# A change to a kernel

A Trainium2 kernel in raw Bass. Each change is traced through the code before it is run; then its result is given, and at the end why.

## The inputs

From the reference program:

~~~python
D_MODEL = 1024
BATCH = 1
SEQ = 512
DEPTH = 2
HEAD_DIM = 64
D_CONV = 512
D_LRU = 512
N_CONV_GROUPS = D_CONV // HEAD_DIM
N_LRU_HEADS = D_LRU // HEAD_DIM
D_MIX = D_CONV + D_LRU
D_IN = 3 * D_CONV + 2 * D_LRU
CONV_A_WIDTH = 3
CONV_B_WIDTH = 4
LRU_C = 8.0
D_FF = 3072
N_EXPERTS = 8
TOP_K = 2
D_FF_EXPERT = 3584
MOE_BLOCK = 128
N_DENSE = (DEPTH + 1) // 2
N_MOE = DEPTH // 2
EPS = 1e-6
kernel_name = "hymba_conv_rglru_moe_trunk"
_drawn_inputs = setup_inputs
def setup_inputs(seed: int = 0) -> dict:
    key = jax.random.key(seed)
    ks = jax.random.split(key, 24)
    f32 = jnp.float32
    def nrm(k, shape, fan_in):
        return jax.random.normal(k, shape, f32) * (fan_in ** -0.5)
    def gain(k, shape):
        return 1.0 + 0.05 * jax.random.normal(k, shape, f32)
    def small(k, shape):
        return 0.02 * jax.random.normal(k, shape, f32)
    u = jax.random.uniform(ks[10], (DEPTH, D_LRU), f32, 0.9, 0.999)
    s_root = u ** (1.0 / LRU_C)
    lam = jnp.log(s_root) - jnp.log1p(-s_root)
    return {
        "x": jax.random.normal(ks[0], (BATCH, SEQ, D_MODEL), f32),
        "norm_mix_g": gain(ks[1], (DEPTH, D_MODEL)),
        "w_in": nrm(ks[2], (DEPTH, D_MODEL, D_IN), D_MODEL),
        "conv_a_w": nrm(ks[3], (DEPTH, CONV_A_WIDTH, D_CONV), CONV_A_WIDTH),
        "conv_a_b": small(ks[4], (DEPTH, D_CONV)),
        "conv_b_w": nrm(ks[5], (DEPTH, CONV_B_WIDTH, D_LRU), CONV_B_WIDTH),
        "conv_b_b": small(ks[6], (DEPTH, D_LRU)),
        "lru_w_r": nrm(ks[7], (DEPTH, N_LRU_HEADS, HEAD_DIM, HEAD_DIM), HEAD_DIM),
        "lru_b_r": small(ks[8], (DEPTH, D_LRU)),
        "lru_w_i": nrm(ks[9], (DEPTH, N_LRU_HEADS, HEAD_DIM, HEAD_DIM), HEAD_DIM),
        "lru_b_i": small(ks[11], (DEPTH, D_LRU)),
        "lru_lambda": lam,
        "mix_out_g": gain(ks[12], (DEPTH, D_MIX)),
        "w_out": nrm(ks[13], (DEPTH, D_MIX, D_MODEL), D_MIX),
        "norm_ffn_g": gain(ks[14], (DEPTH, D_MODEL)),
        "ffn_w1": nrm(ks[15], (N_DENSE, D_MODEL, D_FF), D_MODEL),
        "ffn_w3": nrm(ks[16], (N_DENSE, D_MODEL, D_FF), D_MODEL),
        "ffn_w2": nrm(ks[17], (N_DENSE, D_FF, D_MODEL), D_FF),
        "router_w": nrm(ks[18], (N_MOE, D_MODEL, N_EXPERTS), D_MODEL),
        "expert_w1": nrm(ks[19], (N_MOE, N_EXPERTS, D_MODEL, D_FF_EXPERT), D_MODEL),
        "expert_w3": nrm(ks[20], (N_MOE, N_EXPERTS, D_MODEL, D_FF_EXPERT), D_MODEL),
        "expert_w2": nrm(ks[21], (N_MOE, N_EXPERTS, D_FF_EXPERT, D_MODEL), D_FF_EXPERT),
        "final_g": gain(ks[22], (D_MODEL,)),
    }
def setup_inputs(seed=0):
    import zlib
    import numpy as np
    out = dict(_drawn_inputs(seed))
    spreads = {}
    factors = {'lru_b_r': 4.31, 'lru_b_i': 5.647}
    for name, (base, spread) in spreads.items():
        noise = np.random.default_rng([zlib.crc32(name.encode()), seed]).standard_normal(out[name].shape)
        drawn = base * np.exp(spread * noise) if base else spread * noise
        out[name] = __import__('jax').numpy.asarray(drawn.astype(out[name].dtype))
    for name, factor in factors.items():
        out[name] = (out[name] * factor).astype(out[name].dtype)
    return out
~~~

## The kernel

This version passes the check below. Parts that the changes do not touch are left out, as marked.

~~~python
from contextlib import ExitStack
import concourse.bass as bass
from concourse import mybir
P = 128
F32 = mybir.dt.float32
F32R = mybir.dt.float32r
U32 = mybir.dt.uint32
I32 = mybir.dt.int32
ALU = mybir.AluOpType
ACT = mybir.ActivationFunctionType
AX = mybir.AxisListType.X
D = 1024
T = 512
KD = D // P
TB = T // P
# ... lines 16 to 18 left out
E = 8
EPS = 1e-6
RAW, CONV = 3, 6
UNIT = 2048
MIX_UNITS = 14
SECTIONS = (3, 4, 2, 0, 1)
OUT_ORDER = (0, 2, 3, 1)
FFN_G, MOE_G = 3072 // 256, 3584 // 256
# ... lines 27 to 32 stand in the diff
LEAD = 5
MORE = (2 * T - 1) // WIN
DEEP = (T - 1) // WIN
VIS = E + MORE + 1
# ... lines 37 to 39 left out
MOE_BASE = MIX1_BASE + MIX_UNITS
# ... lines 41 to 46 left out
def build_program(nc, x, norm_mix_g, w_in, conv_a_w, conv_a_b, conv_b_w, conv_b_b, lru_w_r, lru_b_r,
                  lru_w_i, lru_b_i, lru_lambda, mix_out_g, w_out, norm_ffn_g, ffn_w1, ffn_w3, ffn_w2,
                  router_w, expert_w1, expert_w3, expert_w2, final_g, out):
    with ExitStack() as ctx:
# ... lines 51 to 55 left out
        whi = sb("whi", [P, CONV, UNIT], F32R)
        wlo = sb("wlo", [P, CONV, UNIT], F32R)
        XN = sb("XN", [P, 2, KD, T], F32R)
        RES = sb("RES", [P, TB, D], F32)
        OV = sb("OV", [P, 8192], F32)
        hid = sb("hid", [P, 2, 2 * HALF], F32R)
        ident = sb("ident", [P, P], F32)
        tri = sb("tri", [P, P], F32)
        ones = sb("ones", [P, P], F32)
# ... lines 65 to 74 left out
        idx = sb("idx", [P, 2], U32)
        sizes = sb("sizes", [1, E], I32)
        table = sb("table", [1, 8], I32)
        PS = ctx.enter_context(nc.psum_tensor("PS", [P, 8, 512], F32))
# ... lines 79 to 90 left out
        XF = XN.rearrange("p a k n -> p (a k n)")
        XX = XF[:, 0:2 * KD * WIN].rearrange("p (a k n) -> p a k n", a=2, k=KD)
# ... lines 93 to 96 left out
        yt = OV[:, 4608:6656].rearrange("p (b n) -> p b n", b=2)
        c1c = OV[:, 0:2048].rearrange("p (b n) -> p b n", b=2)
        sA, hM = (OV[:, GROUP * i:GROUP * i + GROUP] for i in range(2))
# ... lines 100 to 105 stand in the diff
        m1, i1, m2, i2, gd, zero8 = (vec[:, a:b] for a, b in ((0, 4), (4, 8), (8, 12), (12, 16), (16, 20), (24, 32)))
        extra, cum, cumx, cbase = (rt[12][:, 8 * i:8 * i + 8] for i in range(4))
        pre = OV[:, 6848:6888]
        pos = OV[:, 6912:6952]
        lamw = OV[:, 6656:6784]
        LT = OV[:, 5632:6144]
        S0 = OV[:, 4608:4608 + TB * WIN].rearrange("p (b n) -> p b n", b=TB)
        slots, tokf = OV[:, 5376:5376 + WIN], OV[:, 5568:5568 + TB]
        praw = OV[:, 6784:6848].rearrange("p (k e) -> p k e", k=KD)
        e_T = PS[:, 2:4, :].rearrange("p a (k n) -> p (a k) n", n=P)
# ... lines 116 to 122 stand in the diff
          yout_done sq_done stat_done rt_done yn_done yhi_done ylo_done wout_done res_done
          w1_done w3_done w2_done c1_done s1_done sl_done c3_done s3_done hm_done hh_done hl_done
          hid_zero unit_used up_half a_free h_done T_ready hid_hi hid_ok w1_low w1_sum w1_silu w3_low w3_sum
          y_part y_evac gath_in gT_done ghi_done glo_done y_stored
          log_done log_sb log_T first_sel first_list gd_ok gate_exp sel_ok pos_done addr_ok list_zero zero_out list_out lists_in idx_ok turns sizes_ok table_ok
          fin0 fin1 fin2 fin3 fin_acc fin_ready out_done""".split()
# ... lines 129 to 163 left out
        def mix_gate(eng, l, i):
            if i >= CONV:
                eng.wait_ge(s["z_done"], 10 * l + i - CONV + 1)
            elif l > 0:
                for n in ("w1_done", "w3_done", "w2_done"):
                    eng.wait_ge(s[n], MOE_F)
        def group_gate(eng, part, f, df):
            eng.wait_ge(s[("w1_done", "w3_done", "w2_done")[part]], df + (f - 2))
        def unit_free(eng, du, n):
            eng.wait_ge(s["unit_used"], du + (n + 1))
# ... lines 174 to 184 stand in the diff
            with eng.Fori(0, MORE) as j:
                with eng.If(j < n_more):
                    visit(j + E, *args)
                with eng.Else():
                    eng.nop()
        block = ctx.enter_context(nc.Block())
        @block.sync
        def _(sp):
# ... lines 193 to 198 left out
            for b in range(TB):
                sp.dma_start(RES[:, b, :], x[0, b * P:(b + 1) * P, :]).then_inc(s[f"x{b}"], 16)
                if b == 1:
                    sp.dma_start(gB, norm_mix_g[0].partition_broadcast(P)).then_inc(s["gB0_in"], 16)
            def mixer_units(l):
                for i in range(10):
                    if l == 0 and i == 2:
                        for v, c in rows:
                            sp.dma_start(prow[c:c + v.shape[0], :], v).then_inc(s["prm_in"], 16)
                        sp.dma_start(praw, router_w[0].rearrange("(k p) e -> p k e", p=P)).then_inc(s["rw_in"], 16)
# ... lines 209 to 259 left out
        def _(act):
            act.wait_ge(s["small_ok"], 3)
# ... lines 262 to 264 left out
            act.sem_inc(s["a_free"], 1)
            def split(u0, du, q, halves=(0, 1)):
                r = u0 % RAW
                for h in halves:
                    act.wait_ge(s[f"raw{r}{h}"], q * 16 + 16 * (u0 // RAW + 1))
                    act.activation(whi[:, u0 % CONV, half(h)], raw[:, r, half(h)],
                                   ACT.Copy).then_inc(s["hi_done"], 1)
# ... lines 272 to 420 left out
            def x_split(i):
                act.wait_ge(s["gT_done"], i * 2 + 1)
                for b in range(2):
                    act.activation(XX[:, 0, 4 * b:4 * b + 4, 0:P], PS[:, b, :].rearrange("p (k n) -> p k n", n=P),
                                   ACT.Copy).then_inc(s["ghi_done"], 1)
            def x_split_ext(i):
                act.wait_ge(s["gT_done"], i * 2 + 2)
                act.activation(XX[:, 0, :, P:WIN], e_T[:, :, 0:EXT], ACT.Copy).then_inc(s["ghi_done"], 1)
# ... lines 429 to 433 left out
            def silu(i, g, n):
                act.wait_ge(s["unit_used"], i * UNITS + g * 6 + (CONV + n))
                act.wait_ge(s["h_done"], i * GROUPS + g + 1)
                act.activation(sA, PS[:, 0, :], ACT.Silu).then_inc(s["a_free"], 1)
            def hidden_hi(i, g, bk):
                act.wait_ge(s["T_ready"], i * GROUPS + g + 1)
                act.activation(hidH, PS[:, bk, :], ACT.Copy).then_inc(s["hid_hi"], 1)
            def low_columns(i, g, u, part):
                for p in range(2):
                    if p == 0:
                        act.wait_ge(s["up_half"], i * (2 * GROUPS) + g * 2 + (part + 1))
                    else:
                        act.wait_ge(s["unit_used"], i * UNITS + g * 6 + (CONV + u))
                    act.activation(low[:, pair(p), :], PS[:, pair(p), WIN:2 * WIN],
                                   ACT.Copy).then_inc(s[("w1_low", "w3_low")[part]], 1)
# ... lines 449 to 452 left out
            def heavy_hi(i, g, used):
                act.wait_ge(s["h_done"], i * GROUPS + g + 2)
                act.wait_ge(s["unit_used"], i * UNITS + g * 6 + (CONV + used))
                act.activation(hidH3, hv[:, :, 0:P], ACT.Copy)
                act.activation(hidE3[:, :, 0:EXT], hv[:, :, P:WIN], ACT.Copy).then_inc(s["hid_hi"], 1)
            def light(i):
                silu(i, 0, 2)
                m_split(i, 0, 5, 6, 7, 8)
                hidden_hi(i, 0, 1)
                with act.Fori(1, GROUPS - 1) as g:
                    silu(i, g, 0)
                    m_split(i, g, 3, 4, 5, 6)
                    hidden_hi(i, g, 2)
                    m_split(i, g, 7, 8)
                g = GROUPS - 1
                silu(i, g, 0)
                m_split(i, g, 3, 4, 5, 6)
                hidden_hi(i, g, 2)
                for n in ("w1_low", "w1_silu", "w3_low"):
                    act.sem_inc(s[n], 2 * GROUPS)
            def heavy(i):
                m_split(i, 0, 5, 6)
                low_columns(i, 0, 2, 0)
                heavy_silu(i, 0)
                m_split(i, 0, 7, 8)
                low_columns(i, 0, 4, 1)
                heavy_hi(i, 0, 0)
                with act.Fori(1, GROUPS - 1) as g:
                    m_split(i, g, 3, 4)
                    low_columns(i, g, 0, 0)
                    heavy_silu(i, g)
                    m_split(i, g, 5, 6)
                    low_columns(i, g, 2, 1)
                    m_split(i, g, 7, 8)
                    heavy_hi(i, g, 4)
                g = GROUPS - 1
                m_split(i, g, 3, 4)
                low_columns(i, g, 0, 0)
                heavy_silu(i, g)
                m_split(i, g, 5, 6)
# ... lines 493 to 499 stand in the diff
                    light(i)
                x_split(i + 1)
                x_split_ext(i + 1)
                m_split(i, GROUPS - 1, 7, 8, 9, 10)
                act.wait_ge(s["unit_used"], i * UNITS + (CONV + UNITS))
                act.wait_ge(s["y_stored"], i * 32 + 16)
                if ext:
                    act.activation(yt[0:EXT, 1, :].rearrange("p (a n) -> p a n", a=2), PS[64:64 + EXT, 6:8, :],
                                   ACT.Copy).then_inc(s["y_part"], 1)
                else:
                    act.sem_inc(s["y_part"], 1)
                act.activation(yt[:, 0, :].rearrange("p (a n) -> p a n", a=2), PS[:, 4:6, :],
                               ACT.Copy).then_inc(s["y_evac"], 1)
            for l in range(LAYERS):
# ... lines 514 to 523 left out
                if l == 0:
                    act.wait_ge(s["rw_in"], 16)
                    act.activation(RW[:, :, 0:E], praw, ACT.Copy).then_inc(s["rw_hi"], 1)
# ... lines 527 to 532 left out
                if l:
                    act.wait_ge(s["wout_done"], 2 * TB)
                    for a, b in ((0, TB - 1), (TB - 1, TB)):
                        act.wait_ge(s["log_done"], b)
                        act.activation(LT[0:E, a * P:b * P], PS[0:E, a // 3, a * P:b * P], ACT.Copy).then_inc(s["log_sb"], 1)
                    for i in range(2, LEAD):
                        split(nxt + i, 0, 0)
                if l == 0:
# ... lines 541 to 544 left out
                    for b in range(2):
                        act.wait_ge(s["y_evac"], b + 1)
# ... lines 547 to 553 left out
            x_split(0)
            x_split_ext(0)
            for t in range(4):
# ... lines 557 to 563 stand in the diff
        @block.vector
        def _(dve):
            for n in ("s1_done", "s3_done", "hm_done", "hl_done"):
                dve.sem_inc(s[n], F0)
            for n in ("h_done", "hid_ok"):
                dve.sem_inc(s[n], 1)
            steps = [0]
            def step(ins):
                steps[0] += 1
                ins.then_inc(s["step"], 1)
                dve.wait_ge(s["step"], steps[0])
            def split(u0, du, halves=(0, 1)):
                w = u0 % CONV
                for h in halves:
                    dve.wait_ge(s["hi_done"], du * 2 + (2 * u0 + h + 1))
                    dve.tensor_tensor(wlo[:, w, half(h)], raw[:, u0 % RAW, half(h)], whi[:, w, half(h)].bitcast(F32),
                                      ALU.subtract).then_inc(s["lo_done"], 1)
# ... lines 581 to 587 left out
            def x_lo(n):
                b = n % TB
                if n == 4 * TB - 1:
                    for h in range(2):
                        if h:
                            dve.wait_ge(s["xhi_done"], n + 1)
                        else:
                            dve.wait_ge(s["last_hi"], 1)
                        o = slice(4 * h, 4 * h + 4), slice(b * P, (b + 1) * P)
                        dve.tensor_tensor(XN[:, 1, o[0], o[1]], PS[:, 6 + h, :].rearrange("p (k n) -> p k n", n=P),
                                          XN[:, 0, o[0], o[1]].bitcast(F32),
                                          ALU.subtract).then_inc(s["xlo_done" if h else "last_lo"], 1)
# ... lines 600 to 609 left out
            def start_norm():
                mean(0)
                dve.wait_ge(s["gB0_in"], 16)
# ... lines 613 to 630 left out
            def last_block():
                b, n = TB - 1, 4 * TB - 1
                for h in range(2):
# ... lines 634 to 636 left out
                    else:
                        dve.wait_ge(s["last_wout"], 1)
                    dve.tensor_tensor(RES[:, b, c], RES[:, b, c], PS[:, 2 + h, :],
                                      ALU.add).then_inc(s["res_done" if h else "last_add"], 1)
# ... lines 641 to 794 left out
            def x_split(i):
                for b in range(2):
                    dve.wait_ge(s["ghi_done"], i * 3 + (b + 1))
                    k = slice(4 * b, 4 * b + 4)
                    dve.tensor_tensor(XX[:, 1, k, 0:P], PS[:, b, :].rearrange("p (k n) -> p k n", n=P),
                                      XX[:, 0, k, 0:P].bitcast(F32), ALU.subtract).then_inc(s["glo_done"], 1)
            def x_split_ext(i):
                dve.wait_ge(s["ghi_done"], i * 3 + 3)
                dve.tensor_tensor(XX[:, 1, :, P:WIN], e_T[:, :, 0:EXT], XX[:, 0, :, P:WIN].bitcast(F32),
                                  ALU.subtract).then_inc(s["glo_done"], 1)
# ... lines 805 to 809 left out
            def gated(i, g, n):
                t = i * GROUPS + g
                dve.wait_ge(s["unit_used"], i * UNITS + g * 6 + (CONV + n))
                dve.wait_ge(s["a_free"], t + 2)
                dve.tensor_tensor(hM, PS[:, 2, :], sA, ALU.mult).then_inc(s["h_done"], 1)
            def hidden_lo(i, g, bk):
                dve.wait_ge(s["hid_hi"], i * GROUPS + g + 1)
                dve.tensor_tensor(hidL, PS[:, bk, :], hidH.bitcast(F32), ALU.subtract).then_inc(s["hid_ok"], 1)
            def heavy_sum(i, g, part):
                for p in range(2):
                    dve.wait_ge(s[("w1_low", "w3_low")[part]], i * (2 * GROUPS) + g * 2 + (p + 1))
                    dve.tensor_tensor((up1, hv)[part][:, pair(p), :], PS[:, pair(p), 0:WIN], low[:, pair(p), :],
                                      ALU.add).then_inc(s[("w1_sum", "w3_sum")[part]], 1)
# ... lines 823 to 826 left out
            def heavy_lo(i, g):
                dve.wait_ge(s["hid_hi"], i * GROUPS + g + 1)
                dve.tensor_tensor(hidL3, hv[:, :, 0:P], hidH3.bitcast(F32), ALU.subtract)
                dve.tensor_tensor(hidE3[:, :, 64:64 + EXT], hv[:, :, P:WIN], hidE3[:, :, 0:EXT].bitcast(F32),
                                  ALU.subtract).then_inc(s["hid_ok"], 1)
            def light(i):
                m_split(i, 0, 5, 6)
                gated(i, 0, 4)
                m_split(i, 0, 7, 8)
                hidden_lo(i, 0, 1)
                with dve.Fori(1, GROUPS - 1) as g:
                    m_split(i, g, 3, 4)
                    gated(i, g, 2)
                    m_split(i, g, 5, 6)
                    hidden_lo(i, g, 2)
                    m_split(i, g, 7, 8)
                g = GROUPS - 1
                m_split(i, g, 3, 4)
                gated(i, g, 2)
                m_split(i, g, 5, 6)
                hidden_lo(i, g, 2)
                for n in ("w1_sum", "w3_sum"):
                    dve.sem_inc(s[n], 2 * GROUPS)
            def heavy(i):
                m_split(i, 0, 5, 6)
                heavy_sum(i, 0, 0)
                m_split(i, 0, 7, 8)
                heavy_sum(i, 0, 1)
                heavy_lo(i, 0)
                with dve.Fori(1, GROUPS - 1) as g:
                    m_split(i, g, 3, 4)
                    heavy_sum(i, g, 0)
                    m_split(i, g, 5, 6)
                    heavy_sum(i, g, 1)
                    m_split(i, g, 7, 8)
                    heavy_lo(i, g)
                g = GROUPS - 1
                m_split(i, g, 3, 4)
                heavy_sum(i, g, 0)
# ... lines 866 to 872 stand in the diff
                    light(i)
                x_split(i + 1)
                x_split_ext(i + 1)
                m_split(i, GROUPS - 1, 7, 8, 9, 10)
                dve.wait_ge(s["y_part"], i + 1)
                if ext:
                    dve.tensor_tensor(yt[0:EXT, 1, :].rearrange("p (a n) -> p a n", a=2), PS[0:EXT, 6:8, :],
                                      yt[0:EXT, 1, :].rearrange("p (a n) -> p a n", a=2),
                                      ALU.add).then_inc(s["y_evac"], 1)
                else:
                    dve.sem_inc(s["y_evac"], 1)
# ... lines 884 to 899 left out
            for l in range(LAYERS):
# ... lines 901 to 916 left out
                if l == 0:
                    for h in range(2):
                        with dve.Fori(0, FFN_G // 2 - h) as g:
                            hidden(FFN_BASE + 3 + h * 3 * FFN_G, g * 6, F0 + h * 2 * FFN_G, g * 4, HALF)
                        if h:
                            mean(2 * TB)
                            mean(2 * TB + 1)
                            dve.wait_ge(s["gB_in"], 32)
# ... lines 925 to 931 left out
                        for c in range(2):
                            r = RES[:, 2 * h + c, :].rearrange("p (a n) -> p a n", a=2)
                            dve.tensor_tensor(r, r, PS[:, 4 + 2 * c:6 + 2 * c, :],
                                              ALU.add).then_inc(s["y_evac"], 1)
            def each(v):
                return v.unsqueeze(2).broadcast_to([P, TB, E])
            def every(v):
                return v.unsqueeze(1).broadcast_to([P, TB, E])
            L = PS[:, 2, 0:TB * E].rearrange("p (b e) -> p b e", b=TB)
            eq, k1, L2, k2 = r3[2], r3[3], r3[4], r3[5]
            dve.wait_ge(s["log_T"], 1)
            dve.wait_ge(s["const_ok"], 4)
            def pick(v, m, i, mask):
                step(dve.tensor_reduce(m, v, AX, ALU.max))
                step(dve.tensor_tensor(eq, v, each(m), ALU.is_equal))
# ... lines 947 to 952 stand in the diff
            pick(L2, m2, i2, k2)
            sel0 = pre[:, 0:E]
            pre3 = pre.rearrange("p (b e) -> p b e", e=E)
            step(dve.tensor_tensor(r3[10], k1, k2, ALU.add))
            step(dve.memset(sel0, 0.0))
            for b in range(TB):
                ins = dve.tensor_tensor(pre3[:, b + 1, :], pre3[:, b, :], r3[10][:, b, :], ALU.add)
                if b < TB - 1:
                    step(ins)
            ins.then_inc(s["sel_ok"], 1)
# ... lines 963 to 984 stand in the diff
            step(dve.tensor_tensor_scan(cum, extra, zero8, 0.0, ALU.add, ALU.add))
            step(dve.tensor_tensor(cumx, cum, extra, ALU.subtract))
            step(dve.tensor_scalar(cumx, cumx, float(E - 1), None, ALU.add))
            step(dve.tensor_tensor(cbase, cumx, r3[15][:, 0, :], ALU.subtract))
            w1m = eq
            step(dve.tensor_scalar(w1m, rank, float(WIN), None, ALU.is_ge))
# ... lines 991 to 997 left out
            step(dve.scalar_tensor_tensor(ad, wn, float(VIS), ad, ALU.mult, ALU.add))
            for n, k in enumerate((k1, k2)):
                step(dve.tensor_tensor(eq, ad, k, ALU.mult))
                step(dve.tensor_reduce((i1, i2)[n], eq, AX, ALU.add))
                ins = dve.tensor_copy(addr[:, n, :], (i1, i2)[n])
# ... lines 1003 to 1008 stand in the diff
                step(dve.tensor_scalar(eq[:, 0, :], cum, float(j), None, ALU.is_le))
                step(dve.tensor_reduce(ev[:, j:j + 1], eq[:, 0, :], AX, ALU.add))
            step(dve.tensor_scalar(ev[:, 0:MORE + 1], ev[:, 0:MORE + 1], float(E - 1), None, ALU.min))
            step(dve.tensor_copy(ev[:, 7:8], cum[:, E - 1:E]))
            if MORE + 1 < 7:
                step(dve.memset(ev[:, MORE + 1:7], 0.0))
            dve.tensor_copy(table[:, :], ev[0:1, 0:8]).then_inc(s["table_ok"], 1)
            dve.wait_ge(s["gate_exp"], 1)
# ... lines 1017 to 1029 stand in the diff
                dve.wait_ge(s[f"fin{b}"], 32)
                step(dve.scalar_tensor_tensor(RES[:, b, :], g1, gates[:, 0, b:b + 1], RES[:, b, :], ALU.mult, ALU.add))
                dve.scalar_tensor_tensor(RES[:, b, :], g2, gates[:, 1, b:b + 1], RES[:, b, :], ALU.mult,
# ... lines 1033 to 1048 left out
        def _(pool):
# ... lines 1050 to 1052 left out
            def gain(q, g):
                pool.dma_start(gB, g.partition_broadcast(P)).then_inc(s["gB_in"], 16)
            def gate_weights(l):
                for n, w in enumerate((lru_w_r, lru_w_i)):
                    v = w[l].rearrange("(j two) d e -> two d j e", two=2)
                    for h in range(2):
                        pool.dma_start(BD[64 * h:64 * h + 64, n, :, 64 * h:64 * h + 64], v[h]).then_inc(s["bd_in"], 16)
# ... lines 1060 to 1063 left out
            pool.memset(mhalf, -0.5).then_inc(s["small_ok"], 1)
            pool.memset(eps1, EPS).then_inc(s["small_ok"], 1)
            pool.memset(tiny, 1e-30).then_inc(s["small_ok"], 1)
# ... lines 1067 to 1083 left out
            pool.sem_inc(s["const_ok"], 1)
            pool.wait_ge(s["small_ok"], 3)
# ... lines 1086 to 1100 left out
            for j in range(VIS - E):
                pool.wait_ge(s["w1_done"], F0 + 4 * (j + 1))
                pool.dma_start(y_v[0:P, E + j:E + j + 1, :], zeros).then_inc(s["list_out" if j else "y_stored"], 16)
                pool.dma_start(y_v[P:WIN, E + j:E + j + 1, :], zeros[0:WIN - P]).then_inc(s["list_out"], 16)
# ... lines 1105 to 1116 left out
            pool.dma_start(gF, final_g.partition_broadcast(P)).then_inc(s["gF_in"], 16)
# ... lines 1118 to 1120 left out
            pool.iota(eio, pattern=[[0, TB], [1, E]], base=0, channel_multiplier=0,
                      allow_small_or_imprecise_dtypes=True).then_inc(s["const_ok"], 1)
            pool.iota(slots, pattern=[[1, WIN]], base=0, channel_multiplier=0,
                      allow_small_or_imprecise_dtypes=True).then_inc(s["const_ok"], 1)
            pool.iota(tokf, pattern=[[P, TB]], base=0, channel_multiplier=1,
                      allow_small_or_imprecise_dtypes=True).then_inc(s["const_ok"], 1)
# ... lines 1127 to 1137 left out
            def gather(v, first=False):
                if not first:
                    held(s["gT_done"], v * 2)
                    pool.tensor_copy(idx[:, :], lists[:, :, bass.ds(v, 1)].rearrange("p b one -> p (b one)")
                                     ).then_inc(s["idx_ok"], 1)
# ... lines 1143 to 1147 left out
            def visit(i):
                gather(i + 1)
                held(s["y_evac"], i * 2 + 6)
                for n, (a, b) in enumerate(blocks):
                    pool.dma_start(y_v[a:b, bass.ds(i, 1), :].rearrange("s v n -> s (v n)"),
                                   yt[0:b - a, n, :]).then_inc(s["y_stored"], 16)
                held(s["y_stored"], i * 32 + 48)
                held(s["gath_in"], i * 32 + 64)
# ... lines 1156 to 1182 left out
        def _(pe):
            for n in ("w1_done", "w3_done", "w2_done"):
                pe.sem_inc(s[n], F0)
# ... lines 1186 to 1191 stand in the diff
                    pe.wait_ge(s["s1_done"], MOE_F)
                    pe.wait_ge(s["s3_done"], MOE_F)
                elif q == 2:
                    pe.wait_ge(s["y_evac"], b + 1)
                elif b >= 2:
                    pe.wait_ge(s["xlo_done"], n - 1)
                elif q == 0:
                    pe.wait_ge(s["const_ok"], 1)
# ... lines 1200 to 1203 left out
                for k in range(KD):
                    if n == 4 * TB - 1 and k % 4 == 0:
                        if k:
                            ins.then_inc(s["last_T"], 1)
                            pe.wait_ge(s["xt_done"], n + 1)
                        else:
                            pe.wait_ge(s["last_xt"], 1)
# ... lines 1211 to 1232 left out
            def gate_mm(l, jj, c):
# ... lines 1234 to 1236 left out
                if j == 0:
                    pe.wait_ge(s["bd_in"], 64 * (l + 1))
# ... lines 1239 to 1241 left out
                mm(PS[:, 5, :], BD[:, 1, j, :], xc[:, c, :], True, True).then_inc(s["gate_done"], 1)
# ... lines 1243 to 1251 left out
            def router(b):
# ... lines 1253 to 1255 left out
                for k in range(KD):
                    if b == TB - 1 and k == 0:
                        pe.wait_ge(s["last_lo"], 1)
                    elif b == TB - 1 and k == 4:
                        pe.wait_ge(s["xlo_done"], 4 * TB)
                    mm(PS[0:E, b // 3, cols], RW[:, k, 0:E], XN[:, 0, k, cols], k == 0, False)
                    mm(PS[0:E, b // 3, cols], RW[:, k, E:2 * E], XN[:, 0, k, cols], False, False)
                    ins = mm(PS[0:E, b // 3, cols], RW[:, k, 0:E], XN[:, 1, k, cols], False, k == KD - 1)
# ... lines 1264 to 1272 stand in the diff
                    x_T(0, 2)
                z_tile(l, 0, 1, 0, HALF)
# ... lines 1275 to 1278 left out
                else:
                    pe.wait_ge(s["prm_in"], 128)
                    pe.wait_ge(s["xlo_done"], 3)
                    pe.transpose(PS[:, 4, 0:C_END], prow[0:C_END, :],
                                 ident[0:C_END, 0:C_END]).then_inc(s["prm_T"], 1)
# ... lines 1284 to 1303 left out
                for b, places in ((0, range(4)), (1, range(4)), (0, (4, 5)), (1, (4, 5)), (0, (6, 7)), (1, (6, 7)),
# ... lines 1305 to 1313 left out
                    if l and b == TB - 1:
                        for h in range(2):
# ... lines 1316 to 1321 left out
                            ins.then_inc(s["last_wout" if h == 0 else "wout_done"], 1)
                        x_T(2 * l + 1, 2)
                        continue
                    for pos in places:
                        t = OUT_TILES[pos]
                        if b == 0:
                            pe.wait_ge(s["ylo_done"], 8 * l + pos + 1)
                            pe.wait_ge(s["lo_done"], 2 * (base_of[l] + 10 + pos // 2 + 1))
# ... lines 1330 to 1349 left out
            def up(u0, du, f0, df, t, n, xo):
                b = t % 2
                for part, done, free in ((0, "w1_done", "s1_done"), (1, "w3_done", "s3_done")):
# ... lines 1353 to 1355 left out
                    pe.wait_ge(s[free], df + (f0 + t - 1))
                    bk = 2 * part + b
# ... lines 1358 to 1377 left out
            def channel_mixer(u0, du, f0, df, tiles, n, xo, free, between=None, early=None):
# ... lines 1379 to 1385 left out
                if free is not None:
                    pe.wait_ge(s["y_evac"], free)
# ... lines 1388 to 1410 left out
            def m_up(i, g, n0, part):
                for q in range(2):
                    u = MOE_BASE + n0 + q
                    w = u % CONV
                    for kk in range(4):
                        if kk % 2 == 0:
                            pe.wait_ge(s["lo_done"], i * (2 * UNITS) + g * 12 + (2 * u + kk // 2 + 1))
                        k, a = 4 * q + kk, slice(kk * GROUP, (kk + 1) * GROUP)
                        mm(PS[:, 2 * part, :], XX[:, 0, k, 0:P], whi[:, w, a], k == 0, False)
# ... lines 1420 to 1426 stand in the diff
                    for t in range(4):
                        if q == 0 and t % 2 == 0 and free:
                            pe.wait_ge(s[("w3_sum", "w1_sum")[part]],
                                       i * (2 * GROUPS) + g * 2 + (2 * part - 1 + t // 2))
                        for kk in range(4):
# ... lines 1432 to 1449 stand in the diff
                                a = j * D + h * GROUP
                                ins = mm(PS[:, 4 + h, :], hs[:, t, :], ws[:, w, a:a + GROUP],
                                         opens and hs is hidH3 and ws is whi, closes and hs is hidL3)
                        if ext:
                            for ws in (whi, wlo):
                                for h in range(2):
# ... lines 1456 to 1468 stand in the diff
                    ins = pe.transpose(PS[:, bk, t * P:(t + 1) * P], hM[:, t * P:(t + 1) * P], ident[:, :])
                ins.then_inc(s["T_ready"], 1)
            def light(i):
                pe.wait_ge(s["glo_done"], i * 3 + 2)
# ... lines 1473 to 1492 stand in the diff
                pe.wait_ge(s["hid_ok"], i * GROUPS + (GROUPS + 1))
# ... lines 1494 to 1506 stand in the diff
                gT(i + 1)
                gT_ext()
# ... lines 1509 to 1519 stand in the diff
            def last_turns():
                x_T(2, 0)
# ... lines 1522 to 1526 left out
            mixer(1)
            pe.wait_ge(s["res_done"], 2 * TB)
            for b in range(TB):
# ... lines 1530 to 1549 stand in the diff
def kernel(**inputs):
    import numpy as np
    import concourse.bacc as bacc
# ... lines 1553 to 1563 left out
~~~

## The check

Each version is built for the chip and then run in the instruction-level simulator with its race detector on. The run must end, and the outputs must be finite and agree with the reference within bounds. A version can fail by a data race, a semaphore race, a deadlock, NaN or inf, wrong values, a read of memory that it has not written, or a refusal by the build. The simulator fills memory that was never written with NaN and refuses most reads of bytes that still belong to an earlier tile.

## Change 1, to the kernel above

~~~diff
--- before.py
+++ after.py
@@ -27,6 +27,8 @@
 HALF = T // 2
 WIN = 176
 EXT = WIN - P
+MID = 152
+WIDE = "wide"
 GROUP = 512
 GROUPS = 3584 // GROUP
 UNITS = 6 * GROUPS
@@ -100,6 +102,7 @@
         low, up1, hv = (OV[:, 4 * WIN * i:4 * WIN * (i + 1)].rearrange("p (t n) -> p t n", n=WIN) for i in range(3))
         gF = OV[:, 7168:8192]
         rt = [OV[:, 6656 + 32 * i:6688 + 32 * i] for i in range(16)]
+        above, near, near_at = (rt[1][:, 8 * i:8 * i + TB] for i in range(3))
         r3 = [v.rearrange("p (b e) -> p b e", b=TB) for v in rt]
         eio = r3[15]
         vec = rt[14]
@@ -116,7 +119,7 @@
         x_tok = nc.dram_tensor("x_tok", [T, D], F32)
         y_rows = nc.dram_tensor("y_rows", [VIS * WIN, D], F32)
         l_rows = nc.dram_tensor("l_rows", [WIN * VIS, 1], U32)
-        names = """last_wout last_add last_ss last_xt last_T last_hi last_lo small_ok x0 x1 x2 x3 raw00 raw01 raw10 raw11 raw20 raw21 prm_in bd_in gB0_in gB_in gF_in rw_in
+        names = """near_sel near_pos last_wout last_add last_ss last_xt last_T last_hi last_lo small_ok x0 x1 x2 x3 raw00 raw01 raw10 raw11 raw20 raw21 prm_in bd_in gB0_in gB_in gF_in rw_in
           const_ok bd_zero step prm_T prm_ok lam_exp sp_ok rw_hi rw_ok warm_up
           ss_done mean_done rs_done xt_done xT_done xhi_done xlo_done x_stored
           hi_done lo_done z_done xc_ready gr_used gc_used xa_used gate_done tr_done ti_done T_done S_done
@@ -174,11 +177,11 @@
         def first_windows(eng, visit):
             eng.wait_ge(s["sizes_ok"], 1)
             with eng.Fori(0, E) as v:
-                c = eng.value_load(sizes[0:1, bass.ds(v, 1)], min_val=0, max_val=1)
+                c = eng.value_load(sizes[0:1, bass.ds(v, 1)], min_val=0, max_val=2)
                 with eng.If(c < 1):
-                    visit(v, False)
+                    visit(v, None)
                 with eng.Else():
-                    visit(v, True)
+                    visit(v, c)
         def further_windows(eng, visit, *args):
             eng.wait_ge(s["table_ok"], 1)
             n_more = eng.value_load(table[0:1, 7:8], min_val=0, max_val=MORE)
@@ -493,7 +496,8 @@
                 low_columns(i, g, 2, 1)
                 heavy_hi(i, g, 4)
                 act.sem_inc(s["a_free"], GROUPS)
-            def visit(i, ext):
+            def visit(i, c):
+                ext = c is not None
                 if ext:
                     heavy(i)
                 else:
@@ -557,7 +561,7 @@
                 act.activation(hidE3[:, t, :], ident[:, :], ACT.Copy).then_inc(s["hid_zero"], 1)
             act.wait_ge(s["hid_zero"], 4)
             first_windows(act, visit)
-            further_windows(act, visit, True)
+            further_windows(act, visit, WIDE)
             for b in range(TB):
                 act.wait_ge(s["fin_acc"], b + 1)
                 squares(4 * TB + b, PS[:, 2 * (b % 2):2 * (b % 2) + 2, :].rearrange("p a n -> p (a n)"))
@@ -866,7 +870,8 @@
                 m_split(i, g, 5, 6)
                 heavy_sum(i, g, 1)
                 heavy_lo(i, g)
-            def visit(i, ext):
+            def visit(i, c):
+                ext = c is not None
                 if ext:
                     heavy(i)
                 else:
@@ -947,6 +952,21 @@
                 step(dve.scalar_tensor_tensor(eq, eio, -float(E), eq, ALU.add, ALU.mult))
                 step(dve.tensor_reduce(i, eq, AX, ALU.min))
                 step(dve.scalar_tensor_tensor(mask, eio, -float(E), each(i), ALU.add, ALU.is_equal))
+            step(dve.tensor_copy(near_at, L[:, :, 0]))
+            step(dve.tensor_tensor(eq, L, each(near_at), ALU.is_gt))
+            step(dve.tensor_reduce(above, eq, AX, ALU.add))
+            dve.tensor_scalar(near, above, 2.0, None, ALU.is_lt).then_inc(s["near_sel"], 1)
+            dve.wait_ge(s["near_pos"], 1)
+            step(dve.tensor_copy(near_at, PS[:, 1, 40:44]))
+            for b in range(TB):
+                ins = dve.tensor_scalar(S0[:, b, :], slots, near_at[:, b:b + 1], near[:, b:b + 1],
+                                        ALU.is_equal, ALU.mult)
+            ins.then_inc(s["first_sel"], 1)
+            split(MOE_BASE + 2, 0, (0,))
+            dve.wait_ge(s["first_list"], 1)
+            dve.tensor_copy(idx[:, 0:1], PS[:, 3, 0:1])
+            dve.tensor_copy(idx[0:WIN - P, 1:2], PS[0:WIN - P, 3, 1:2]).then_inc(s["idx_ok"], 1)
+            split(MOE_BASE + 2, 0, (1,))
             pick(L, m1, i1, k1)
             step(dve.tensor_scalar(L2, k1, -2.0, 1.0, ALU.mult, ALU.add))
             step(dve.scalar_tensor_tensor(L2, L2, BIG, L, ALU.mult, ALU.min))
@@ -963,22 +983,15 @@
             dve.wait_ge(s["sel_ok"], 1)
             dve.tensor_tensor(gd, m2, m1, ALU.subtract).then_inc(s["gd_ok"], 1)
             step(dve.memset(zero8, 0.0))
-            step(dve.memset(yt[0:WIN - P, 1, :], 0.0))
             dve.wait_ge(s["pos_done"], 1)
             step(dve.tensor_copy(pos, PS[:, 1, 0:40]))
             rank = pos[:, 0:32].rearrange("p (b e) -> p b e", b=TB)
             count = pos[:, 32:40]
             wn, ad = r3[11], r3[13]
-            for b in range(TB):
-                ins = dve.tensor_scalar(S0[:, b, :], slots, pos[:, E * b:E * b + 1], r3[10][:, b, 0:1],
-                                        ALU.is_equal, ALU.mult)
-            ins.then_inc(s["first_sel"], 1)
             step(dve.tensor_scalar(cum, count, float(P), None, ALU.is_gt))
+            step(dve.scalar_tensor_tensor(cum, count, float(MID), cum, ALU.is_gt, ALU.add))
             dve.tensor_copy(sizes[:, :], cum[0:1, :]).then_inc(s["sizes_ok"], 1)
             dve.wait_ge(s["sizes_ok"], 1)
-            dve.wait_ge(s["first_list"], 1)
-            dve.tensor_copy(idx[:, 0:1], PS[:, 3, 0:1])
-            dve.tensor_copy(idx[0:WIN - P, 1:2], PS[0:WIN - P, 3, 1:2]).then_inc(s["idx_ok"], 1)
             step(dve.tensor_scalar(extra, count, float(WIN), None, ALU.is_gt))
             for d in range(2, DEEP + 1):
                 step(dve.scalar_tensor_tensor(extra, count, float(WIN * d), extra, ALU.is_gt, ALU.add))
@@ -1003,6 +1016,11 @@
                 if n == 0:
                     step(ins)
             ins.then_inc(s["addr_ok"], 1)
+            x_split(0)
+            x_split_ext(0)
+            for i in range(3, LEAD):
+                split(MOE_BASE + i, 0)
+            step(dve.memset(yt[0:WIN - P, 1, :], 0.0))
             step(dve.memset(m1, 0.0))
             ev = rt[0]
             for j in range(MORE + 1):
@@ -1017,13 +1035,8 @@
             step(dve.tensor_scalar(gates[:, 0, :], gates[:, 1, :], 1.0, None, ALU.add))
             step(dve.reciprocal(gates[:, 0, :], gates[:, 0, :]))
             step(dve.tensor_tensor(gates[:, 1, :], gates[:, 1, :], gates[:, 0, :], ALU.mult))
-            split(MOE_BASE + 2, 0)
-            x_split(0)
-            x_split_ext(0)
-            for i in range(3, LEAD):
-                split(MOE_BASE + i, 0)
             first_windows(dve, visit)
-            further_windows(dve, visit, True)
+            further_windows(dve, visit, WIDE)
             dve.wait_ge(s["gF_in"], 16)
             def add_experts(b):
                 g1, g2 = (OV[:, D * (j % 7):D * (j % 7) + D] for j in (2 * b, 2 * b + 1))
@@ -1186,6 +1199,9 @@
             pe.sem_inc(s["unit_used"], CONV)
             def mm(out_, lhsT, rhs, start, stop):
                 return pe.matmul(out_, lhsT, rhs, start=start, stop=stop, skip_group_check=True)
+            def keep_busy(n, bk):
+                for _ in range(n):
+                    mm(PS[:, bk, 0:P], ident[:, :], ones[:, :], True, True)
             def x_T(q, b):
                 n = q * TB + b
                 if q == 2 and b < 2:
@@ -1264,9 +1280,12 @@
                 ins.then_inc(s["log_done"], 1)
             def mixer(l):
                 if l == 0:
+                    pe.wait_ge(s["const_ok"], 1)
+                    keep_busy(10, 6)
                     x_T(0, 0)
                     x_T(0, 1)
                     pe.wait_ge(s["ss_done"], TB)
+                    keep_busy(14, 3)
                 pe.wait_ge(s["xlo_done"], 8 * l + 2)
                 z_tile(l, 0, 0, 0, HALF)
                 if l == 0:
@@ -1420,7 +1439,7 @@
                         mm(PS[:, 2 * part, :], XX[:, 0, k, 0:P], wlo[:, w, a], False, False)
                         ins = mm(PS[:, 2 * part, :], XX[:, 1, k, 0:P], whi[:, w, a], False, k == KD - 1)
                     ins.then_inc(s["unit_used"], 1)
-            def heavy_up(i, g, n0, part, free):
+            def heavy_up(i, g, n0, part, free, width):
                 for q in range(2):
                     u = MOE_BASE + n0 + q
                     w = u % CONV
@@ -1432,18 +1451,21 @@
                             if t == 0 and kk % 2 == 0:
                                 pe.wait_ge(s["lo_done"], i * (2 * UNITS) + g * 12 + (2 * u + kk // 2 + 1))
                             k, a = 4 * q + kk, slice(kk * GROUP + t * P, kk * GROUP + (t + 1) * P)
-                            mm(PS[:, t, 0:2 * WIN], whi[:, w, a], XX[:, :, k, :], k == 0, False)
-                            ins = mm(PS[:, t, 0:WIN], wlo[:, w, a], XX[:, 0, k, :], False, k == KD - 1)
+                            both = PS[:, t, 0:2 * WIN].rearrange("p (a n) -> p a n", a=2)
+                            mm(both[:, :, 0:width], whi[:, w, a], XX[:, :, k, 0:width], k == 0, False)
+                            ins = mm(PS[:, t, 0:width], wlo[:, w, a], XX[:, 0, k, 0:width], False, k == KD - 1)
                         if q and t == 1:
                             ins.then_inc(s["up_half"], 1)
                     ins.then_inc(s["unit_used"], 1)
-            def m_down(i, g, n0, first, last, ext):
+            def m_down(i, g, n0, first, last, ext, quarters=(0, 1, 2, 3)):
                 for q in range(2):
                     u = MOE_BASE + n0 + q
                     w = u % CONV
                     for j in range(2):
+                        t = 2 * q + j
+                        if t not in quarters:
+                            continue
                         pe.wait_ge(s["lo_done"], i * (2 * UNITS) + g * 12 + (2 * u + j + 1))
-                        t = 2 * q + j
                         opens, closes = first and t == 0, last and t == 3
                         for hs, ws in ((hidH3, whi), (hidH3, wlo), (hidL3, whi)):
                             for h in range(2):
@@ -1456,13 +1478,15 @@
                                     a = j * D + h * GROUP
                                     ins = mm(PS[:, 6 + h, :], hidE3[:, t, :], ws[:, w, a:a + GROUP],
                                              opens and ws is whi, closes and ws is wlo)
-                    ins.then_inc(s["unit_used"], 1)
+                        if j:
+                            ins.then_inc(s["unit_used"], 1)
             def group_down(i, g, ext):
                 with pe.If(g < 2):
                     pe.wait_ge(s["y_evac"], i * 2 + 4)
-                    m_down(i, g, 2, True, False, ext)
+                    m_down(i, g, 2, True, False, ext, (0,))
                 with pe.Else():
-                    m_down(i, g, 2, False, False, ext)
+                    m_down(i, g, 2, False, False, ext, (0,))
+                m_down(i, g, 2, False, False, ext, (1, 2, 3))
             def m_T(i, g, bk):
                 pe.wait_ge(s["h_done"], i * GROUPS + g + 2)
                 for t in range(4):
@@ -1473,20 +1497,16 @@
                 m_up(i, 0, 0, 0)
                 pe.wait_ge(s["glo_done"], i * 3 + 3)
                 m_up(i, 0, 2, 1)
-                pe.wait_ge(s["a_free"], i * GROUPS + 2)
-                m_up(i, 1, -2, 0)
-                m_T(i, 0, 1)
-                m_up(i, 1, 0, 1)
-                pe.wait_ge(s["y_evac"], i * 2 + 4)
-                pe.wait_ge(s["hid_ok"], i * GROUPS + 2)
-                m_down(i, 1, 2, True, False, False)
-                m_T(i, 1, 2)
-                with pe.Fori(2, GROUPS) as g:
+                with pe.Fori(1, GROUPS) as g:
                     pe.wait_ge(s["a_free"], i * GROUPS + g + 1)
                     m_up(i, g, -2, 0)
+                    with pe.If(g < 2):
+                        m_T(i, 0, 1)
+                    with pe.Else():
+                        pe.wait_ge(s["hid_ok"], i * GROUPS + g + 1)
+                    m_up(i, g, 0, 1)
                     pe.wait_ge(s["hid_ok"], i * GROUPS + g + 1)
-                    m_up(i, g, 0, 1)
-                    m_down(i, g, 2, False, False, False)
+                    group_down(i, g, False)
                     m_T(i, g, 2)
                 pe.wait_ge(s["a_free"], i * GROUPS + (GROUPS + 1))
                 gT(i + 1)
@@ -1494,13 +1514,22 @@
                 gT_ext()
                 m_down(i, 0, UNITS - 2, False, True, False)
                 pe.sem_inc(s["up_half"], 2 * GROUPS)
-            def heavy(i):
+            def heavy_ups(i, g, n0, free, c):
+                def both(width):
+                    heavy_up(i, g, n0, 0, free, width)
+                    heavy_up(i, g, n0 + 2, 1, True, width)
+                if c is WIDE:
+                    both(WIN)
+                else:
+                    with pe.If(c < 2):
+                        both(MID)
+                    with pe.Else():
+                        both(WIN)
+            def heavy(i, c):
                 pe.wait_ge(s["glo_done"], i * 3 + 3)
-                heavy_up(i, 0, 0, 0, False)
-                heavy_up(i, 0, 2, 1, True)
+                heavy_ups(i, 0, 0, False, WIDE)
                 with pe.Fori(1, GROUPS) as g:
-                    heavy_up(i, g, -2, 0, True)
-                    heavy_up(i, g, 0, 1, True)
+                    heavy_ups(i, g, -2, True, c)
                     pe.wait_ge(s["hid_ok"], i * GROUPS + g + 1)
                     group_down(i, g, True)
                 pe.wait_ge(s["w3_sum"], i * (2 * GROUPS) + 2 * GROUPS)
@@ -1509,11 +1538,11 @@
                 pe.wait_ge(s["hid_ok"], i * GROUPS + (GROUPS + 1))
                 m_down(i, 0, UNITS - 2, False, True, True)
                 pe.sem_inc(s["T_ready"], GROUPS)
-            def visit(i, ext):
-                if ext:
-                    heavy(i)
+            def visit(i, c):
+                if c is None:
+                    light(i)
                 else:
-                    light(i)
+                    heavy(i, c)
             mixer(0)
             pe.wait_ge(s["xlo_done"], 6)
             pe.wait_ge(s["res_done"], 4)
@@ -1530,20 +1559,35 @@
                 pe.wait_ge(s["log_sb"], 1 if b < TB - 1 else 2)
                 ins = pe.transpose(PS[:, 2, E * b:E * b + E], LT[0:E, b * P:b * P + P], ident[0:E, 0:E])
             ins.then_inc(s["log_T"], 1)
-            pe.wait_ge(s["sel_ok"], 1)
-            mm(PS[:, 1, 0:32], tri[:, :], rt[10], True, False)
-            mm(PS[:, 1, 0:32], ones[:, :], pre[:, 0:32], False, True)
-            mm(PS[:, 1, 32:40], ones[:, :], pre[:, 32:40], True, True).then_inc(s["pos_done"], 1)
+            keep_busy(4, 4)
+            pe.wait_ge(s["near_sel"], 1)
+            mm(PS[:, 1, 40:44], tri[:, :], near, True, False)
+            for b in range(TB - 1):
+                ins = mm(PS[:, 1, 41 + b:44], ones[:, :], near[:, b:b + 1].broadcast_to([P, TB - 1 - b]), False,
+                         b == TB - 2)
+            ins.then_inc(s["near_pos"], 1)
+            keep_busy(8, 4)
             pe.wait_ge(s["first_sel"], 1)
             for b in range(TB):
                 mm(PS[:, 3, 0:1], S0[:, b, 0:P], tokf[:, b:b + 1], b == 0, b == TB - 1)
             for b in range(TB):
                 ins = mm(PS[0:WIN - P, 3, 1:2], S0[:, b, P:WIN], tokf[:, b:b + 1], b == 0, b == TB - 1)
             ins.then_inc(s["first_list"], 1)
+            keep_busy(14, 4)
+            pe.wait_ge(s["sel_ok"], 1)
+            mm(PS[:, 1, 0:32], tri[:, :], rt[10], True, False)
+            mm(PS[:, 1, 0:32], ones[:, :], pre[:, 0:32], False, True)
+            mm(PS[:, 1, 32:40], ones[:, :], pre[:, 32:40], True, True).then_inc(s["pos_done"], 1)
+            keep_busy(10, 4)
             gT(0)
             gT_ext()
+            for n in range(3):
+                pe.wait_ge(s["ghi_done"], n + 1)
+                keep_busy(4, 4)
+            pe.wait_ge(s["glo_done"], 2)
+            keep_busy(4, 4)
             first_windows(pe, visit)
-            further_windows(pe, visit, True)
+            further_windows(pe, visit, WIDE)
 _INS = ["x", "norm_mix_g", "w_in", "conv_a_w", "conv_a_b", "conv_b_w", "conv_b_b", "lru_w_r", "lru_b_r",
         "lru_w_i", "lru_b_i", "lru_lambda", "mix_out_g", "w_out", "norm_ffn_g", "ffn_w1", "ffn_w3", "ffn_w2",
         "router_w", "expert_w1", "expert_w3", "expert_w2", "final_g"]
~~~

### Trace

1. The hunks, in order.
 - Constants `MID = 152` and `WIDE`.
 - `above, near, near_at`: three 4-column views of `rt[1]` (OV 6688:6692, 6696:6700, 6704:6708).
 - Semaphores `near_sel`, `near_pos`.
 - `first_windows`: size 0..2, passed as `c`; ACT and DVE `visit` take `c`, with `ext = c is not None`.
 - DVE: expert 0's selection, S0 and `idx` move ahead of `pick`; half splits of MOE_BASE+2 are interleaved; `sizes` gains the MID term; `x_split(0)`, later splits and the yt memset move.
 - PE: `keep_busy` in banks 6, 3 and 4; `heavy_up` takes a width; `m_down` takes quarters; `light` is one loop; `heavy_ups` branches on `c`; the list matmuls come before the position matmuls; ghi/glo waits are added.

2. Is `near` the right mask? `eq = L > L[:,:,0]`, `above` sums over the experts, and `near = above < 2` marks tokens with expert 0 in the top two, which is what `r3[10][:, b, 0:1]` gave, ties aside. Each intermediate passes through `step`. L is the only PSUM tensor input. PE waits for `near_sel`, and DVE waits for `near_pos` before it overwrites `near_at`. It closes.

3. Is the new rank right? The `tri` product fills bank 1 columns 40:44 with start. For b=0, `ones` adds near[0] to 41:44 (3 columns); b=1 adds to 42:44; b=2 adds to 43:44 with stop. Block 3 thus receives blocks 0, 1 and 2, matching the cumulative `pre`. The widths are 3, 2 and 1, equal to the broadcasts. Bank 1 earlier held router block 3's logits, which ACT evacuates before `log_sb` reaches 2, and PE waited on that. It closes.

4. S0 occupies OV 4608:5312, clear of `slots` at 5376:5552, `tokf` at 5568 and LT at 5632. `near` and `near_at` are ordered by the `near_pos` round trip and by `step`. `first_sel` is incremented by the last S0 write. Both lists go to bank 3, columns 0 and 1; the second start clears bits, not data, and column 0 is already complete. `first_list` orders the two idx copies. It closes.

5. Can the earlier splits block? `split(MOE_BASE+2, 0, (0,))` waits for hi_done; ACT makes that half after `log_sb` and needs only raw data. Slot (MOE_BASE+2)%6 last held mixer unit 10, a w_out unit, and ACT has waited for `wout_done` 2*TB. The lo_done order +2, +3, +4 is unchanged. It closes.

6. Does `keep_busy` overwrite live banks?
 - Bank 6 precedes the first transposes, on the same engine.
 - Bank 3 precedes the z tiles. The printed waits `xlo_done >= n-1` and the bank-6/7 read in `x_lo` fit transposes alternating over banks 4 to 7.
 - Bank 4 follows `res_done` 2*TB and precedes the `m_down` start.
 - `ones` must be written by const_ok 1; the lines that fill it are left out.
 No fault is shown.

7. Does the quartered `m_down` count correctly? Call (0,) runs only q=0, j=0, with no increment. Call (1,2,3) runs t=1 and increments, then t=2, then t=3 and increments. That is two `unit_used`, as before. `opens` falls on t=0 of the first call. It closes.

8. Does `light` keep its order? At g=1: a_free i*7+2, m_up, m_T(0) into bank 1, m_up, hid_ok i*7+2, group_down with the y_evac wait, m_T(1) into bank 2. At g=4: a_free and hid_ok i*7+5. At g=6: i*7+7. This matches the old sequence. It closes.

9. Does MID leave unwritten bytes? Group 0 runs WIDE, so columns 0:176 and 176:352 of banks 0..3 are written. At width 152 the last 24 columns of each half keep finite group-0 values. Each slot is its own column, and such an expert has at most 152 tokens, so those rows are never addressed by a token. `both[:, :, 0:width]` and `XX[:, :, k, 0:width]` are both [P,2,152], 304 columns within the bank. `cum` becomes 0, 1 or 2, inside max_val 2, and `pe.If(c < 2)` uses the value loaded in the enclosing loop. It closes.

10. Does the late memset of yt[0:48,1,:] (OV 5632:6656) collide? LT's readers finished before `log_T`. DVE runs it, with `step`, before its first visit. ACT's write of that part and Pool's store come after DVE's increments within the visit. It closes.

11. What did the moved PE block take with it? Old PE order: position matmuls and `pos_done`, then `pe.wait_ge(s["first_sel"], 1)`, then the lists, then `gT(0)`. Old DVE order: `pos_done`, `tensor_copy(pos, PS[:, 1, 0:40])` with `step`, then S0 and `first_sel`. So `first_sel` also told PE that DVE had finished reading bank 1.

 New PE order: `first_sel`, lists, `sel_ok`, position matmuls, `pos_done`, `keep_busy(10, 4)`, `gT(0)`. New DVE order: `first_sel` and idx, then the picks, then `sel_ok`, then the wait for `pos_done` and the copy of bank 1 columns 0:40. Both DVE signals that PE waits on now precede the copy.

12. Does `gT(0)` write bank 1? `x_split` reads `PS[:, b, :]` for b = 0 and 1 after `gT_done`, so `gT` fills banks 0 and 1, columns 0:40 included. Does anything else order it after the pos copy? Its data come from the first gather, which rests on `idx_ok`; that is now incremented before `pick` and carries no news of the copy. `keep_busy` waits on nothing. `step` is waited on by DVE alone. `sizes_ok`, the first signal after the copy, is waited on by PE only in `first_windows`, after `gT(0)`. The ghi/glo waits also follow `gT(0)`.

 The body of `gT` is left out. In `light` the bank wait stands outside it (`a_free` before `gT(i + 1)`), which suggests that `gT` waits only for gathered rows. The gather has both picks to finish in, so it may well be done by `pos_done`; then only ten small matmuls separate PE from the overwrite. That is delay, not order. The Trainium skill's PSUM page says that a TensorE write and a VectorE access in one bank and quadrant must be semaphore-guarded, since the hardware does not arbitrate.

13. Do the same moves expose other banks? `gT_ext` writes banks 2 and 3. L in bank 2 is last read between the two picks, before `sel_ok`; bank 3 is read by the idx copies, also before `sel_ok`. Both close. Only the pos copy in bank 1 lies after every signal PE has seen.

14. Can the new waits deadlock? DVE reaches `x_split(0)` after `addr_ok`; ACT's share needs `gT_done`, which needs idx and the gather. `gate_exp` depends on `gd_ok`, incremented earlier. After the `ghi_done` waits, PE's `glo_done` 2 needs only DVE. No cycle shows.

15. The remaining fault is the unordered pair: DVE's read of `PS[:, 1, 0:40]` and PE's `gT(0)` write to bank 1. The values would probably still be right in time, so a race report is likelier than wrong numbers. The doubt is a wait inside the omitted `gT` or gather lines. The forecast is a data race in PSUM.

Verdict before the run: it fails with a data race (chance of passing: 30 in 100).

### Result

The version failed with a data race.

~~~text
PsumBankConflict: PSUM bank conflict (core 0): PE WRITE(PS) and the earlier DVE READ(PS) both use PSUM bank 1, partitions 0-31, and nothing orders them: the earlier instruction is DVE instruction #685 and engine PE is only synchronized with DVE instructions through #682.
Prior Instruction I-3288 : DVE TensorCopy wait:S[pos_done]>=1 out=[dt.float32@OV_set+6912:[[8192, 128], [1, 40]]] in=[dt.float32@PS_set+512:[[4096, 128], [1, 40]]]  update:S[step]++1
Current Instruction I-7601 :  PE Matmult out=[dt.float32@PS_set+512:[[4096, 128], [1, 128]]] in=[dt.float32@ident_set:[[128, 128], [1, 128]], dt.float32@OV_set+3072:[[8192, 128], [1, 128]]] start_tensor_calc=True stop_tensor_calc=True is_transpose=True tile_size=(128, 128) tile_position=(0, 0) 
~~~

## Trying a fix

Steps 11 and 12 found this. DVE instruction #685 (I-3288) is `step(dve.tensor_copy(pos, PS[:, 1, 0:40]))`; I-7601 is a transpose of `gT(0)` into bank 1, with PE synchronized only through #682. `sizes_ok` is the first cross-engine signal after that copy.

~~~diff
--- before.py
+++ after.py
@@ -1580,4 +1580,5 @@
             mm(PS[:, 1, 32:40], ones[:, :], pre[:, 32:40], True, True).then_inc(s["pos_done"], 1)
             keep_busy(10, 4)
+            pe.wait_ge(s["sizes_ok"], 1)
             gT(0)
             gT_ext()
~~~

DVE waits for the `pos` copy through `step` and only then issues the write of `sizes` that increments `sizes_ok`, so PE enters `gT(0)` after the read of bank 1. Between `pos_done` and `sizes_ok` DVE needs nothing from `gT`, so no cycle arises, and the later wait for 1 stays true. The remaining risk is a second fault in the earlier gather or the new width branch, neither reached by the first run. Chance of passing: 82 in 100.

The patched version passed the check.

The run confirms that the added wait orders `gT(0)` after the read of bank 1; it was not run on a chip. The patch cures the fault and keeps every hunk. It gives up overlap of `gT(0)` with the two threshold steps and the `sizes` write; the wait could also stand before `keep_busy(10, 4)`. "neither reached by the first run" is likely false of the gather: the reported transpose reads OV+3072, likely gathered rows.

## Why change 1 failed

The deciding rule is from the message and the Trainium skill's PSUM page: two engines on one bank and quadrant need a semaphore. An overlap raises `PSUM_COLLISION`, and colliding reads mostly return wrong data, here ranks and counts. Before the change, `first_sel` was raised after the stepped copy, and PE waited on it before `gT(0)`. The change raises `first_sel` before that copy, and `sel_ok` also precedes it. Whether the two would overlap on a chip was not tried; nothing in the printed code prevents it.

The trace in hindsight. The forecast was right, and steps 11 and 12 decided it. Step 12 rested on the left-out body of `gT`; the message settles that doubt. Step 6 rested on the left-out lines that fill `ones` and on inferred transpose banks. Step 14's finding of no deadlock agrees with the patched version, which ran to its end with the same waits and one more.

To carry over. When a semaphore increment, or the wait for it, is moved earlier, list every access that the pair used to order. Check that each conflicting access on another engine is still ordered by a signal raised after the first access is complete; in PSUM, accesses to the same bank and quadrant conflict.
